# A change to a kernel

A Trainium2 kernel in raw Bass for eight cores. Each change is traced through the code before it is run; then its result is given, and at the end why.

## The inputs

From the reference program:

~~~python
D_MODEL = 1024
BATCH = 2
SEQ = 8192
DEPTH = 2
N_MEM = 256
D_A = D_MODEL // 2
D_B = D_MODEL // 2
A_KERNEL = 31
B_KERNEL = 3
D_EVEN_IN = 2 * D_A + 3 * D_B
CHUNK = 128
C_GROUPS = 8
D_C = D_MODEL
C_GROUP_DIM = D_C // C_GROUPS
XA_HEADS = 4
XA_HEAD_DIM = D_MODEL // XA_HEADS
D_FF = ((8 * D_MODEL // 3 + 255) // 256) * 256
N_EVEN = (DEPTH + 1) // 2
N_ODD = DEPTH // 2
RMS_EPS = 1e-6
LN_EPS = 1e-5
kernel_name = 'hybrid_conv_sgu_memxattn_encoder'
def setup_inputs(seed: int = 0) -> dict:
    key = jax.random.key(seed)
    ks = iter(jax.random.split(key, 40))
    def nrm(shape, scale):
        return jax.random.normal(next(ks), shape, jnp.float32) * scale
    def gain(shape):
        return 1.0 + 0.1 * jax.random.normal(next(ks), shape, jnp.float32)
    D = D_MODEL
    return {
        'x': nrm((BATCH, SEQ, D), 1.0),
        'mem': nrm((BATCH, N_MEM, D), 1.0),
        'g_mix': gain((DEPTH, D)),
        'g_xattn': gain((DEPTH, D)),
        'g_mem': gain((DEPTH, D)),
        'g_ffn': gain((DEPTH, D)),
        'g_final': gain((D,)),
        'ev_w_in': nrm((N_EVEN, D, D_EVEN_IN), D ** -0.5),
        'ev_a_conv_w': nrm((N_EVEN, A_KERNEL, D_A), A_KERNEL ** -0.5),
        'ev_a_conv_b': nrm((N_EVEN, D_A), 0.02),
        'ev_a_ln_g': gain((N_EVEN, D_A)),
        'ev_a_ln_b': nrm((N_EVEN, D_A), 0.02),
        'ev_b_conv_w': nrm((N_EVEN, B_KERNEL, D_B), B_KERNEL ** -0.5),
        'ev_b_conv_b': nrm((N_EVEN, D_B), 0.02),
        'ev_w_out': nrm((N_EVEN, D_A + D_B, D), (D_A + D_B) ** -0.5),
        'od_w_in': nrm((N_ODD, D, 2 * D_C), D ** -0.5),
        'od_c_ln_g': gain((N_ODD, D_C)),
        'od_c_ln_b': nrm((N_ODD, D_C), 0.02),
        'od_w_s': nrm((N_ODD, C_GROUPS, CHUNK, CHUNK), CHUNK ** -0.5),
        'od_b_s': gain((N_ODD, C_GROUPS, CHUNK)),
        'od_w_out': nrm((N_ODD, D_C, D), D_C ** -0.5),
        'xa_w_q': nrm((DEPTH, D, D), D ** -0.5),
        'xa_w_k': nrm((DEPTH, D, D), D ** -0.5),
        'xa_w_v': nrm((DEPTH, D, D), D ** -0.5),
        'xa_w_o': nrm((DEPTH, D, D), D ** -0.5),
        'ffn_w_gate': nrm((DEPTH, D, D_FF), D ** -0.5),
        'ffn_w_up': nrm((DEPTH, D, D_FF), D ** -0.5),
        'ffn_w_down': nrm((DEPTH, D_FF, D), D_FF ** -0.5),
    }
~~~

## The kernel

This version passes the check below. Parts that the changes do not touch are left out, as marked.

~~~python
import numpy as np
import concourse.bass as bass
import concourse.mybir as mybir
from contextlib import ExitStack
from concourse.bass_utils import run_bass_kernel_spmd
F32 = mybir.dt.float32
BF16 = mybir.dt.bfloat16
AF = mybir.ActivationFunctionType
ALU = mybir.AluOpType
NCORES = 8
D = 1024
KC = 8
SEQ = 8192
TCORE = 2048
TH = 1024
NHALF = 2
TT = 512
NTT = TH // TT
HALO = 16
XROWS = TH + 2 * HALO
NHX = 3 * HALO
# ... lines 22 to 31 left out
V_LAG, V_LAB, V_CBW, V_CBB, V_LCG, V_LCB, NV = 72, 76, 80, 92, 96, 104, 112
NPH = 8
CPB = 128 // NPH
NG = 512 // CPB
ML = TH // NPH
# ... lines 37 to 42 left out
class Tally:
    def __init__(self, sems, known):
        self.sems, self.known = sems, known
        self.count, self.moment = {}, {}
    def up(self, sem, *key, by=1):
        self.count[sem] = self.count.get(sem, 0) + by
        self.moment[(sem,) + key] = self.count[sem]
        return self.sems[sem], by
    def at(self, sem, *key):
# ... lines 52 to 59 stand in the diff
SEMS += [f"w{i}" for i in range(NS)] + [f"x{i}{k}" for i in range(4) for k in range(4)]
SEMS += [f"o{k}{i}" for i in range(4) for k in range(4)]
class Mem:
    def __init__(self, nc):
        self.nc = nc
        self.off = SB_BASE
        self.hbm()
        self.sbuf()
        self.ps = [nc.alloc_psum_tensor(f"ps{i}", [128, TT], F32) for i in range(8)]
    def sb(self, name, shape, dtype):
        n = 4 if dtype == F32 else 2
        for s in shape[1:]:
            n *= s
        off = (self.off + 31) // 32 * 32
        t = self.nc.alloc_sbuf_tensor_at(name, list(shape), dtype, offset=off)
        self.off = off + n
        assert self.off <= SB_LIMIT, (name, self.off)
        return t
# ... lines 78 to 97 left out
    def sbuf(self):
        sb = self.sb
        self.hb = [sb(f"hT{i}", [128, KC, TT], F32) for i in range(4)]
        h_end, self.off = self.off, self.off - 2 * KC * TT * 4
        self.wmx = [sb(f"wmx{i}", [128, 4, NSH, 128], BF16) for i in range(4)]
        assert self.off <= h_end
        self.off = h_end
        self.nT = sb("nT", [128, KC, TH], BF16)
        self.nTh = sb("nTh", [128, KC, NHX], BF16)
        self.aE = sb("aE", [128, 2, NPH, 2, 4], BF16)
        self.bE = sb("bE", [128, 4, 2], BF16)
        self.ident = sb("ident", [128, 128], F32)
        self.ones = sb("ones", [128, 128], BF16)
        self.identb = sb("identb", [128, 128], BF16)
        self.vec = sb("vec", [128, NV], F32)
        wt_off = (self.off + 31) // 32 * 32
        self.wt = sb("wt", [128, NG * NSH * NPH], BF16)
        self.mask = sb("mask", [128, CPB], BF16)
        self.mask32 = sb("mask32", [128, CPB], F32)
# ... lines 117 to 124 stand in the diff
        r0 = (self.off + 31) // 32 * 32
        self.rs = [sb(f"rs{i}", [128, TT], F32) for i in range(2)]
        r_end, self.off = self.off, r0
        self.pR = sb("pR", [128, 4, TT], BF16)
        assert self.off == r_end
        self.t32 = [sb(f"t{i}", [128, TT], F32) for i in range(4)]
        self.memnT = sb("memnT", [128, 2, KC, NMEM], BF16)
        self.sgb = sb("sgb", [128, 8, 128], F32)
        g_end, self.off = self.off, self.off - 8 * 128 * 4
        self.kT = sb("kT", [128, 4, NMEM], BF16)
        self.vT = sb("vT", [128, 4, NMEM], BF16)
        assert self.off == g_end
        self.small = sb("small", [128, 16], F32)
        self.epsc = sb("epsc", [128, 2], F32)
        u0 = self.off
        self.ac = sb("ac", [128, NPH, 512], F32)
        self.off -= NPH * 512 * 4
        self.hTh = sb("hTh", [128, KC, NHX], F32)
        self.off = u0
        self.mst = sb("mst", [128, KC, NMEM], F32)
        self.a_ext = sb("a_ext", [128, 2, NPH, 2, ME], BF16)
        a1 = self.off
        self.aP = sb("aP", [128, 2, 8, 2, ME], BF16)
        a2, self.off = self.off, a1
        self.yB = sb("yB", [128, 4, TH], BF16)
        self.off = a2
        self.b_ext = sb("b_ext", [128, 4, XROWS], BF16)
        w0 = self.off
        self.wm = [sb(f"wm{i}", [128, 4, NSH, 128], BF16) for i in range(NWM)]
        u_end = self.off
        self.off = w0 + 2 * 4 * NSH * 128 * 2
        self.yA = sb("yA", [128, 4, NPH, ML], BF16)
        assert self.off <= u_end
        self.off = u0
        self.y = sb("y", [128, KC, TH], BF16)
        self.v_ln = sb("v_ln", [128, 8, D], BF16)
        self.vg4 = sb("vg4", [128, 4, D], F32)
        l1_end, self.off = self.off, u0
        self.qk = sb("qk", [128, KC, 4 * NMEM], BF16)
        self.vo = sb("vo", [128, KC, D], BF16)
        self.pT = sb("pT", [128, KC, TH], BF16)
        self.off = u0
        self.hid = sb("hid", [128, FC, TH], BF16)
        self.off = max(self.off, l1_end)
        rsn1 = sb("rsn1", [128, TT], F32)
        self.sqacc = sb("sqacc", [128, TT], F32)
# ... lines 171 to 177 stand in the diff
    plan = []
    def slab(name, w, c0, cw, kc, done):
        rows = kc * 128
        plan.append((name, cw, kc, w[c0 * rows:(c0 + cw) * rows].rearrange("(p x) -> p x", p=128), done))
    for h in range(NHALF):
        last = 1 if h else -1
        slab(("va", h), m.ev_w_in, 0, 256, KC, ("av", h, 1, last))
        slab(("ga", h), m.ev_w_in, 512, 256, KC, ("ag", h, 1, last))
        slab(("vb", h), m.ev_w_in, 256, 256, KC, ("av", h, 3, last))
        slab(("gb", h), m.ev_w_in, 768, 256, KC, ("ag", h, 3, last))
        slab(("h", h), m.ev_w_in, 1024, 512, KC, ("bh", h, 3, last))
        slab(("c", h), m.ev_w_in, 2048, 512, KC, ("bc", h, 3, last))
        slab(("b", h), m.ev_w_in, 1536, 512, KC, ("gb", h, 3, 1))
        for i in range(2):
            slab(("o", h, i), m.ev_w_out, i * 512, 512, KC, ("oproj", h, 1, 4 * i + 3))
# ... lines 193 to 227 left out
        before = [x for x in dict.fromkeys(held[s:s + n]) if x is not None]
# ... lines 229 to 232 left out
class Program:
# ... lines 234 to 236 left out
        self.up, self.at = self.tally.up, self.tally.at
# ... lines 238 to 254 left out
    def load(self, e, *name):
        s, cw, kc, src, before = self.slabs[name]
        for done in before:
            e.wait_ge(*self.at(*done))
        e.dma_start(out=self.m.wbuf[:, s * WSLOT:s * WSLOT + kc * cw], in_=src).then_inc(*self.up(f"w{s}", name, by=16))
# ... lines 260 to 271 left out
    def psum(self, *name):
        return self.m.ps[self.place[name]]
    def temp(self, e, name, end, of=4):
        i = self.temp_i % of
        self.temp_i += 1
        if self.temp_end[i] is not None:
            e.wait_ge(*self.at(*self.temp_end[i]))
        self.temp_end[i] = end
        self.place[("t",) + name] = i
        return self.m.t32[i]
    def tbuf(self, *name):
        return self.m.t32[self.place[("t",) + name]]
# ... lines 284 to 298 left out
    def group(self, e, name, end, pairs, n=TT, split=None, ready=None):
        ps = self.bank(e, name, end)
        out = ps[:, 0:n] if split is None else ps[:, 0:n].rearrange("p (a b) -> p a b", a=split)
        for i, (l, r) in enumerate(pairs):
            for moment in ready[i] if ready is not None else ():
                e.wait_ge(*self.at(*moment))
            ins = e.matmul(out, lhsT=l, rhs=r, start=(i == 0), stop=(i == len(pairs) - 1))
        ins.then_inc(*self.up(*name))
# ... lines 307 to 334 left out
        return [("pTa" if self.by_act((s, c)) else "pTd", l, h, s, c) for c in (4 * tt + 2, 4 * tt + 3)]
    def tok(self, tt):
        return slice(tt * TT, (tt + 1) * TT)
    def normed(self, p, h, tt):
        return [[("nT", p, h, tt, k)] for k in range(KC)]
    def ph(self, t, tt):
        w = TT // NPH
        return t[:, :, tt * w:(tt + 1) * w]
    def yBq(self, j):
        return self.m.yB[:, j, :].rearrange("p (q m) -> p q m", q=NPH)
    def wm_of(self, h, q):
        return self.m.wmx[q - NWM] if h == 0 and q >= NWM else self.m.wm[q % NWM]
    def pe(self, e):
        e.wait_ge(*self.at("init", "ones"))
        for h in range(NHALF):
            self.pe_l0(e, h)
        for h in range(NHALF):
            self.pe_xa(e, 0, h)
        for h in range(NHALF):
# ... lines 354 to 360 left out
    def pe_square_sums(self, e, key, ks, n=TT):
        m = self.m
        for k in ks:
            if k == 0:
                self.bank(e, ("sum",) + key, ("ln",) + key, hold=True)
            q = m.sq[self.pe_sq % 4]
            self.pe_sq += 1
            e.wait_ge(*self.at("sq", *key, k))
            e.matmul(self.psum("sum", *key)[:, 0:n], lhsT=m.ones[:, :], rhs=q[:, 0:n], start=(k == 0),
                     stop=(k == KC - 1)).then_inc(*self.up("sum", *key, k))
# ... lines 371 to 378 left out
    def pe_total(self, e, p, h, step):
# ... lines 380 to 382 left out
        if u < 2 and s == 11:
            ps = self.bank(e, ("tot", p, h, u), ("tln", p, h, u), hold=True)
            e.wait_ge(*self.at("addp" if p == L1 else "add", p, h, u, 7))
            e.matmul(ps[:, :], lhsT=self.m.ones[:, :], rhs=self.m.sq[u][:, :], start=True,
                     stop=True).then_inc(*self.up("tot", p, h, u))
    def pe_l0(self, e, h):
        m, up, at = self.m, self.up, self.at
        first = h == 0
        def project(kind, end, slab, jl, j, tt, fresh=False):
            self.first_use(e, *slab)
            w = self.slab(*slab)
            if tt < 0:
                pairs = [(w[:, k, jl * 128:(jl + 1) * 128], m.nTh[:, k, :]) for k in range(KC)]
                ready = [[("nTh", k)] for k in range(KC)]
            else:
                pairs = [(w[:, k, jl * 128:(jl + 1) * 128], m.nT[:, k, self.tok(tt)]) for k in range(KC)]
                ready = self.normed(L0, h, tt)
            self.group(e, (kind, h, j, tt), (end, h, j, tt), pairs, NHX if tt < 0 else TT,
                       ready=ready if fresh else None)
# ... lines 402 to 407 left out
        def conv(u):
            e.wait_ge(*at(f"ar{u}", h))
            for x in range(4):
                q = 4 * u + x
                e.wait_ge(*at("wmd" if q == 7 and not first else "wm", h, q, 3))
                w = self.wm_of(h, q)
                ps = self.bank(e, ("conv", h, q), ("ac", h, q))
                for gl in range(4):
                    for d in range(NSH):
                        ins = e.matmul(ps[:, gl * ML:(gl + 1) * ML],
                                       lhsT=m.aP[:, u, 4 * (x % 2) + gl, x // 2, d:d + ML],
                                       rhs=w[:, gl, d, :], start=(d == 0), stop=(d == NSH - 1))
                ins.then_inc(*up("conv", h, q))
        def back(j, hq):
            ps = self.bank(e, ("back", h, j, hq), ("yA", h, j, hq))
            for i in range(4):
                if j == 0:
# ... lines 425 to 430 stand in the diff
                self.first_use(e, slab, h)
                w = self.slab(slab, h)
                groups.append(((kind, h, j, tt), (end, h, j, tt),
                               [(w[:, k, (j % 2) * 128:(j % 2 + 1) * 128], m.nT[:, k, self.tok(tt)]) for k in range(KC)]))
            self.groups_by_operand(e, groups, self.normed(L0, h, tt))
        if first:
# ... lines 437 to 441 left out
            side_by_side([("av", "aext", "va", 0), ("av", "aext", "va", 1)], 0)
# ... lines 443 to 468 left out
            if first:
                a_value(j, -1)
                a_gate(j, -1)
            elif j == 2:
                self.pe_square_sums(e, ("mem", 0), range(2, 6), NMEM)
        for j in range(4):
# ... lines 475 to 501 stand in the diff
            w, c = self.slab("o", h, mc // 4), slice((mc % 4) * 128, (mc % 4 + 1) * 128)
            pairs = [(w[:, 4 + j, c], self.ph(self.yBq(j), tt)) for j in range(4)]
            pairs += [(w[:, j, c], self.ph(m.yA[:, j, :, :], tt)) for j in range(4)]
            ready = [[("yB", h, j, tt)] for j in range(4)] + [[("yA", h, j, 1)] for j in range(4)]
            self.group(e, ("oproj", h, tt, mc), ("res", L0, h, tt, mc), pairs, split=NPH, ready=None if mc else ready)
            if n in (8, 12):
                self.pe_next_sum(e, nxt[n // 12])
    def pe_xa(self, e, l, h):
        m, up, at = self.m, self.up, self.at
        p = (XA0, XA1)[l]
        step = 0
        def memory(kind, slab, s, total=False):
# ... lines 514 to 516 left out
            for j in range(4):
                self.group(e, (kind, l, s, j), ("kvc", l, s, kind, j),
# ... lines 519 to 569 left out
        if h == 0:
            if l == 0:
                e.wait_ge(*at("memn", KC - 1, 1))
# ... lines 573 to 607 left out
        m, up, at = self.m, self.up, self.at
# ... lines 609 to 654 left out
    def pe_position_sums(self, e):
        m = self.m
        e.wait_ge(*self.at("ws", 0))
# ... lines 658 to 660 left out
        m, up, at = self.m, self.up, self.at
        step = 0
        for tt in range(NTT):
# ... lines 664 to 673 left out
        for tt in range(NTT):
# ... lines 675 to 696 left out
    def act(self, e):
        e.wait_ge(*self.at("init", "eps"))
        e.wait_ge(*self.at("vec", 0))
# ... lines 700 to 711 left out
    def act_square(self, e, key, k, src, n=TT):
        q = self.sqbuf(e, ("sum", *key, k))
        e.activation(out=q[:, 0:n], in_=src, func=AF.Square).then_inc(*self.up("sq", *key, k))
# ... lines 715 to 723 left out
    def act_rstd(self, e, key, end, n=TT):
        m = self.m
        t = self.temp(e, ("ln",) + key, ("rstd",) + key)
        e.wait_ge(*self.at("sum", *key, KC - 1))
        e.activation(out=t[:, 0:n], in_=self.psum("sum", *key)[:, 0:n], func=AF.Ln, scale=1.0 / D,
                     bias=m.epsc[:, 0:1]).then_inc(*self.up("ln", *key))
        r = self.rsbuf(e, key, end)
        e.wait_ge(*self.at("ln", *key))
        e.activation(out=r[:, 0:n], in_=t[:, 0:n], func=AF.Exp, scale=-0.5).then_inc(*self.up("rstd", *key))
    def act_stat(self, e, p, h, step):
# ... lines 734 to 738 left out
        if k < KC:
            if k == 0:
                if (p, h, u) != (XA0, 0, 0):
                    q = (p, h, 0) if u else ((p, 0, 1) if h else (p - 1, 1, 1))
                    e.wait_ge(*self.at("addp" if q[0] == L1 else "add", *q, 7))
            elif k > 2:
                e.wait_ge(*self.at("addp" if p == L1 else "add", p, h, u, k - 2))
            e.wait_ge(*self.at("res", *((p, 0) if h else (p - 1, 1)), u, k))
            out = m.sqacc if k == 0 else m.sqf[(k - 1) % 2]
            e.activation(out=out[:, :], in_=src[:, k, :], func=AF.Square).then_inc(*self.up("stq", p, h, u, k))
        elif k == 13:
            t = self.temp(e, ("ln", p, h, u), ("trs", p, h, u), of=2 if p == L1 else 4)
            e.wait_ge(*self.at("tot", p, h, u))
            e.activation(out=t[:, :], in_=self.psum("tot", p, h, u)[:, :], func=AF.Ln, scale=1.0 / D,
                         bias=m.epsc[:, 0:1]).then_inc(*self.up("tln", p, h, u))
            if (p, h) != (XA0, 0):
                e.wait_ge(*self.at("nT", p, h, u, KC - 1))
            e.wait_ge(*self.at("tln", p, h, u))
            e.activation(out=m.rsn[u][:, :], in_=t[:, :], func=AF.Exp, scale=-0.5).then_inc(*self.up("trs", p, h, u))
    def act_l0(self, e, h):
        m, up, at = self.m, self.up, self.at
        first = h == 0
# ... lines 761 to 763 left out
        def halo_square(k):
            if k == 0:
                e.wait_ge(*at("xh", 0))
            self.act_square(e, ("halo",), k, m.hTh[:, k, :], NHX)
        def mem_square(k):
            if k == 0:
                e.wait_ge(*at("mst", 0))
            self.act_square(e, ("mem", 0), k, m.mst[:, k, :], NMEM)
        def gate(j, tt):
            n = NHX if tt < 0 else TT
            t = self.temp(e, ("sig", h, j, tt), ("aext", h, j, tt))
            e.wait_ge(*at("ag", h, j, tt))
            e.activation(out=t[:, 0:n], in_=self.psum("ag", h, j, tt)[:, 0:n],
                         func=AF.Sigmoid).then_inc(*up("sig", h, j, tt))
        if first:
            e.activation(out=m.lsm[:, 0:1], in_=m.epsc[:, 0:1], func=AF.Ln).then_inc(*up("lsm", "table", 0))
# ... lines 780 to 787 left out
            e.activation(out=m.lsm[:, 0:1], in_=m.epsc[:, 0:1], func=AF.Ln).then_inc(*up("lsm", "table", 1))
# ... lines 789 to 793 left out
        else:
            self.sq_end[0], self.sq_end[1] = ("sum", "x", 2, KC - 1), ("sum", "x", 3, KC - 1)
            for j in range(4):
                gate(j, 0)
        for j in range(4):
# ... lines 799 to 802 left out
            if not first and j == 2:
                for k in range(2, 6):
                    mem_square(k)
            if first:
                gate(j, -1)
            if not first and j == 2:
# ... lines 809 to 814 stand in the diff
                t = self.temp(e, ("bt", h, j, tt), ("bext", h, j, tt))
# ... lines 816 to 847 stand in the diff
                    e.wait_ge(*at(f"x{i}{k // 2}", 0))
                    self.act_next_square(e, ("x", i), k, m.hb[i][:, k, :])
            for i in (2, 3):
                self.act_rstd(e, ("x", i), ("nT", L0, 1, i - 2, KC - 1))
        else:
            for tt in range(NTT):
                for k in range(KC):
                    e.wait_ge(*at("res", L0, 0, tt, k))
                    self.act_next_square(e, ("r", tt), k, m.hb[tt][:, k, :])
            for tt in range(NTT):
                self.act_rstd(e, ("r", tt), ("nT", XA0, 0, tt, KC - 1))
    def act_xa(self, e, l, h):
        m, up, at = self.m, self.up, self.at
        p = (XA0, XA1)[l]
        step = 0
        def memory(kind, dst, s, stat=False):
            nonlocal step
            for j in range(4):
# ... lines 866 to 871 left out
                e.activation(out=dst[:, j, :], in_=self.psum(kind, l, s, j)[:, 0:NMEM], func=AF.Copy,
                             scale=1.0 / 16.0 if kind == "kp" else 1.0).then_inc(*up("kvc", l, s, kind, j))
# ... lines 874 to 884 left out
        def scores(u):
# ... lines 886 to 891 left out
            for j in range(2):
                e.activation(out=m.pR[:, i, j * NMEM:(j + 1) * NMEM],
                             in_=self.psum("scr", l, h, *u)[:, j * NMEM:(j + 1) * NMEM], func=AF.Exp,
                             bias=m.lsm[:, 2 * i + j:2 * i + j + 1],
                             accum_out=m.lsm[:, 8 + 2 * i + j:9 + 2 * i + j]).then_inc(*up("exp", l, h, *u, j))
# ... lines 897 to 939 left out
    def act_ff(self, e, l, h):
        m, up, at = self.m, self.up, self.at
# ... lines 942 to 954 left out
        if p == FF1 and h == 1:
            order = self.last_order()
            for n, (s, part) in enumerate(order):
                tt, cols = self.part(part)
                if s == 0:
                    e.wait_ge(*(at("fin", 0, KC - 1) if tt else at("add", p, h, 1, KC - 1)))
                elif n > 3:
                    e.wait_ge(*at("fadd", *order[n - 2]))
                e.wait_ge(*at("res", p, h, part, s))
                q = m.sqf[n % 2] if s else self.final_acc(tt)
                e.activation(out=q[:, cols], in_=m.hb[2 + tt][:, s, cols], func=AF.Square).then_inc(*up("fsq", s, part))
                if s == KC - 1:
                    t = self.temp(e, ("fln", part), ("frs", part))
                    e.wait_ge(*at("fsum", part))
                    e.activation(out=t[:, cols], in_=self.psum("fsum", part)[:, 0:cols.stop - cols.start], func=AF.Ln,
                                 scale=1.0 / D, bias=m.epsc[:, 0:1]).then_inc(*up("fln", part))
                    e.wait_ge(*at("fln", part))
                    e.activation(out=m.rs[tt][:, cols], in_=t[:, cols], func=AF.Exp,
                                 scale=-0.5).then_inc(*up("frs", part))
# ... lines 974 to 979 left out
    def act_l1(self, e, h):
        m, up, at = self.m, self.up, self.at
        step = 0
        def factors(tt):
            e.wait_ge(*at("bnv", h, tt * 4 + 3))
            e.activation(out=m.small[:, 8:12], in_=m.small[:, 0:8].rearrange("p (c two) -> p c two", two=2)[:, :, 1],
                         func=AF.Ln, bias=m.epsc[:, 1:2]).then_inc(*up("lsr", h, tt, 0))
            e.wait_ge(*at("lsr", h, tt, 0))
            e.activation(out=m.small[:, 12:16], in_=m.small[:, 8:12], func=AF.Exp,
                         scale=-0.5).then_inc(*up("lsr", h, tt, 1))
        for tt in range(NTT):
# ... lines 991 to 1002 left out
        for tt in range(NTT):
# ... lines 1004 to 1012 left out
    def dve(self, e):
        m = self.m
        e.wait_ge(*self.at("init", "ident"))
        e.tensor_reduce(out=m.mask32[:, :], in_=m.ident[:, :].rearrange("p (a b) -> p b a", b=CPB),
                        axis=mybir.AxisListType.X, op=ALU.add).then_inc(*self.up("mask", 0))
        e.tensor_copy(out=m.identb[:, :], in_=m.ident[:, :]).then_inc(*self.up("identb", 0))
        e.wait_ge(*self.at("mask", 0))
        e.tensor_copy(out=m.mask[:, :], in_=m.mask32[:, :]).then_inc(*self.up("mask", 1))
        e.wait_ge(*self.at("vec", 0))
# ... lines 1022 to 1045 left out
    def dve_scale(self, e, p, h, tt, ks):
# ... lines 1047 to 1050 left out
        for k in ks:
            if k == 0:
                if self.nT_free(p, h, tt) is not None:
                    e.wait_ge(*self.at(*self.nT_free(p, h, tt)))
                e.wait_ge(*(self.at("rstd", *key) if early else self.at("trs", *((p, 0) if h else (p - 1, 1)), tt)))
            g = GCOL[p] + k
            e.scalar_tensor_tensor(out=m.nT[:, k, self.tok(tt)], in0=m.hb[2 * h + tt][:, k, :],
                                   scalar=m.vec[:, g:g + 1], in1=r[:, :], op0=ALU.mult,
                                   op1=ALU.mult).then_inc(*self.up("nT", p, h, tt, k))
    def dve_halo(self, e, ks):
        m = self.m
        r = m.rs[self.place["rs", "halo"]]
        for k in ks:
            if k == 0:
                e.wait_ge(*self.at("rstd", "halo"))
            e.scalar_tensor_tensor(out=m.nTh[:, k, :], in0=m.hTh[:, k, :], scalar=m.vec[:, V_GMIX + k:V_GMIX + k + 1],
                                   in1=r[:, 0:NHX], op0=ALU.mult, op1=ALU.mult).then_inc(*self.up("nTh", k))
    def dve_residual(self, e, p, h, tt, mc, *name, phased=False):
# ... lines 1069 to 1073 left out
        e.tensor_tensor(out=r, in0=r, in1=ps, op=ALU.add).then_inc(*self.up("res", p, h, tt, mc))
    def dve_stat(self, e, p, h, step):
# ... lines 1076 to 1080 left out
        e.wait_ge(*self.at("add", p, h, u, k - 1) if k > 1 else self.at("stq", p, h, u, 0))
        e.wait_ge(*self.at("stq", p, h, u, k))
        out = m.sqacc if k < KC - 1 else m.sq[u]
        e.tensor_tensor(out=out[:, :], in0=m.sqacc[:, :], in1=m.sqf[(k - 1) % 2][:, :],
                        op=ALU.add).then_inc(*self.up("add", p, h, u, k))
    def dve_l0(self, e, h):
        m, up, at = self.m, self.up, self.at
        first = h == 0
        def gated(j, tt):
            ps, t = self.psum("av", h, j, tt), self.tbuf("sig", h, j, tt)
            e.wait_ge(*at("av", h, j, tt))
            e.wait_ge(*at("sig", h, j, tt))
            body, edge = m.a_ext[:, j // 2, :, j % 2, :], m.aE[:, j // 2, :, j % 2, :]
# ... lines 1094 to 1103 left out
            ins.then_inc(*up("aext", h, j, tt))
        def short(j):
            for tt in (0, 1, -1) if first else (0, 1):
                ps, t = self.psum("bc", h, j, tt), self.tbuf("bt", h, j, tt)
                e.wait_ge(*at("bc", h, j, tt))
                e.wait_ge(*at("bt", h, j, tt))
                body, edge = m.b_ext[:, j, :], m.bE[:, j, :]
                if tt >= 0:
                    pieces = [(body, 1 + tt * TT, 0, TT)]
                    if first and tt == 1:
                        pieces.append((edge, 0, TT - 1, 1))
                else:
                    pieces = [(body, 0, HALO - 1, 1), (body, 1 + TH, HALO, 1), (edge, 1, 2 * HALO, 1)]
                for to, o0, i0, w in pieces:
                    ins = e.tensor_tensor(out=to[:, o0:o0 + w], in0=ps[:, i0:i0 + w], in1=t[:, i0:i0 + w],
                                          op=ALU.mult)
                ins.then_inc(*up("bext", h, j, tt))
        def conv(u):
            for x in range(4):
                q = 4 * u + x
                e.wait_ge(*at("conv", h, q))
                if q == 0:
                    e.wait_ge(*at("cab", 0))
                    if not first:
                        e.wait_ge(*at("memn", KC - 1, 1))
                    e.wait_ge(*at("aw0", h))
                    e.wait_ge(*at("aw1", h))
                e.tensor_tensor(
                    out=m.ac[:, :, q * 64:(q + 1) * 64].rearrange("p q (g c) -> p q g c", c=CPB),
                    in0=self.psum("conv", h, q)[:, :].rearrange("p (g q c) -> p q g c", g=4, c=CPB),
                    in1=m.cab[:, q * 64:(q + 1) * 64].rearrange("p (g c) -> p g c", c=CPB).unsqueeze(1).to_broadcast(
                        [128, NPH, 4, CPB]), op=ALU.add).then_inc(*up("ac", h, q))
                if q == 3 and not first:
                    self.build_block(e, h, 7, "wmd")
        def stats(u):
            e.wait_ge(*at("ac", h, 4 * u + 3))
            for q in range(NPH):
                e.bn_stats(out=m.lst[:, q, u * SD:(u + 1) * SD],
                           in_=m.ac[:, q, u * 256:(u + 1) * 256]).then_inc(*up("bns", h, u, q))
        def norm(qs):
            for q in qs:
                if q == 0:
                    e.wait_ge(*at("lsm", h, 1))
# ... lines 1147 to 1155 stand in the diff
                            op=ALU.mult).then_inc(*up("yB", h, j, tt))
        def memory(ks):
            r = m.rs[self.place["rs", "mem", 0]]
            for k in ks:
                if k == 0:
                    e.wait_ge(*at("rstd", "mem", 0))
                for l in range(2):
                    g = V_GMEM + l * 8 + k
                    e.scalar_tensor_tensor(out=m.memnT[:, l, k, :], in0=m.mst[:, k, :], scalar=m.vec[:, g:g + 1],
                                           in1=r[:, 0:NMEM], op0=ALU.mult, op1=ALU.mult).then_inc(*up("memn", k, l))
# ... lines 1166 to 1178 left out
        for j in range(4):
# ... lines 1180 to 1184 left out
            elif j % 2:
                u = j // 2
                e.wait_ge(*at("aw%d" % u, 0))
                e.wait_ge(*at("aext", 0, 3, -1))
                e.tensor_copy(out=m.a_ext[:, u, :, :, 0:2], in_=m.aE[:, u, :, :, 0:2])
                e.tensor_copy(out=m.a_ext[:, u, :, :, ME - 2:ME], in_=m.aE[:, u, :, :, 2:4]).then_inc(*up("edge", u))
            if not first and j == 2:
                memory((0,))
            if not first and j == 3:
                memory(range(5, 8))
        if not first:
# ... lines 1196 to 1222 stand in the diff
            if 11 <= n <= 13:
                self.dve_scale(e, *nxt, 0, {11: (0, 1), 12: (2, 3, 4), 13: (5, 6, 7)}[n])
            if n in (14, 15) and not first:
                self.dve_scale(e, XA0, 0, 1, range(2) if n == 14 else range(2, 5))
            self.dve_residual(e, L0, h, tt, mc, "oproj", h, tt, mc, phased=True)
            if n < 7:
# ... lines 1229 to 1235 left out
    def dve_next_add(self, e, key, ks):
        m = self.m
        for k in ks:
            e.wait_ge(*self.at("xadd", *key, k - 1) if k > 1 else self.at("xsq", *key, 0))
            e.wait_ge(*self.at("xsq", *key, k))
            if k == KC - 1 and key == ("x", 2):
                e.wait_ge(*self.at("sum", "x", 1, KC - 1))
            if k == KC - 1 and key == ("r", 0):
                e.wait_ge(*self.at("sum", "mem", 0, KC - 1))
            out = m.rsn[0] if k < KC - 1 else self.next_sq(key)
            e.tensor_tensor(out=out[:, :], in0=m.rsn[0][:, :], in1=self.tbuf("xsq", *key, k)[:, :],
                            op=ALU.add).then_inc(*self.up("xadd", *key, k))
    def dve_xa(self, e, l, h):
        m, up, at = self.m, self.up, self.at
# ... lines 1250 to 1253 left out
        def scale():
# ... lines 1255 to 1261 left out
        def query_keys(s):
            for c in range(1, KC, 2):
                e.wait_ge(*at("qkp", l, s, c))
                e.tensor_copy(out=m.qk[:, c, s * 512:(s + 1) * 512],
                              in_=self.psum("qkp", l, s, c)[:, :]).then_inc(*up("qkd", l, s, c))
        def values_out(s):
            for i in range(1, 8, 2):
                kk = 4 * s + i // 2
                e.wait_ge(*at("vop", l, s, i))
                e.tensor_copy(out=m.vo[:, kk, 512:1024],
                              in_=self.psum("vop", l, s, i)[:, :]).then_inc(*up("vod", l, s, i))
# ... lines 1273 to 1278 left out
        def inverse(u):
            i = self.slot(h, u)
            e.wait_ge(*at("exp", l, h, *u, 1))
            e.reciprocal(out=m.lsm[:, 16 + 2 * i:18 + 2 * i],
                         in_=m.lsm[:, 8 + 2 * i:10 + 2 * i]).then_inc(*up("rcp", l, h, *u))
# ... lines 1284 to 1344 left out
    def dve_ff(self, e, l, h):
        m, up, at = self.m, self.up, self.at
# ... lines 1347 to 1349 left out
        for s in range(6):
            for tt in range(NTT):
                for fl in range(4 if s < 5 else 2):
# ... lines 1353 to 1358 left out
                    e.tensor_tensor(out=m.hid[:, f, self.tok(tt)], in0=self.psum("up", l, h, f, tt)[:, :],
                                    in1=self.tbuf("silu", l, h, f, tt)[:, :],
                                    op=ALU.mult).then_inc(*up("hid", l, h, f, tt))
# ... lines 1362 to 1376 left out
    def dve_last(self, e):
        m, up, at = self.m, self.up, self.at
        order = self.last_order()
        def add(n):
# ... lines 1381 to 1389 left out
            e.tensor_tensor(out=out[:, cols], in0=acc[:, cols], in1=m.sqf[n % 2][:, cols],
                            op=ALU.add).then_inc(*up("fadd", s, part))
        for n, (s, part) in enumerate(order):
# ... lines 1393 to 1401 left out
            e.tensor_tensor(out=x, in0=x, in1=self.psum("down", 1, 1, s, part)[:, 0:cols.stop - cols.start],
                            op=ALU.add).then_inc(*up("res", FF1, 1, part, s))
# ... lines 1404 to 1406 left out
    def dve_finish(self, e, i, ks, part=0):
# ... lines 1408 to 1411 left out
        for k in ks:
            x = m.hb[i][:, k, cols]
            e.scalar_tensor_tensor(out=x, in0=x, scalar=m.vec[:, V_GFIN + k:V_GFIN + k + 1], in1=r[:, cols],
                                   op0=ALU.mult, op1=ALU.mult).then_inc(*self.up("fin", i, k) if part < 2 else self.up("fin", i, part, k))
    def dve_position_offsets(self, e):
        m = self.m
        e.wait_ge(*self.at("sgbd", 0))
        for g in range(8):
            if g % 4 == 0:
                e.wait_ge(*self.at("wsm", g // 4))
            e.scalar_tensor_tensor(out=m.sgb[:, g, :], in0=self.psum("wsm", g // 4)[:, (g % 4) * 128:(g % 4 + 1) * 128],
                                   scalar=m.vec[:, V_LCB + g:V_LCB + g + 1], in1=m.sgb[:, g, :], op0=ALU.mult,
                                   op1=ALU.add).then_inc(*self.up("sgb", g))
    def dve_l1(self, e, h):
        m, up, at = self.m, self.up, self.at
        def value_norm(c):
# ... lines 1428 to 1430 left out
            e.tensor_scalar(out=m.v_ln[:, c, :], in0=m.vg4[:, cc, :], scalar1=m.small[:, 2 * cc:2 * cc + 1],
                            scalar2=m.small[:, 12 + cc:13 + cc], op0=ALU.subtract,
                            op1=ALU.mult).then_inc(*up("vln", h, c))
        if h == 0:
            e.wait_ge(*at("sgb", 7))
        for tt in range(NTT):
# ... lines 1437 to 1449 left out
        for tt in range(NTT):
            for g in range(8):
                t1 = m.t32[2 + g % 2]
                e.wait_ge(*at("mix", h, tt, g))
                e.scalar_tensor_tensor(
# ... lines 1455 to 1458 left out
                    op1=ALU.add).then_inc(*up("t1", h, tt, g))
# ... lines 1460 to 1463 left out
                e.tensor_tensor(out=m.y[:, g, self.tok(tt)], in0=t1[:, :], in1=self.tbuf("ug", h, tt, g)[:, :],
                                op=ALU.mult).then_inc(*up("y", h, tt, g))
# ... lines 1466 to 1471 left out
    def build_block(self, e, h, q, sem):
        m = self.m
        w = self.wm_of(h, q)
        if h and q >= NWM:
            e.wait_ge(*self.at("conv", h, q - NWM))
        for gl in range(4):
            c0 = (q * 4 + gl) * NSH * NPH
            if gl or (q and sem == "wm"):
                e.wait_ge(*self.at(sem, h, q, gl - 1) if gl else self.at(sem, h, q - 1, 3))
            e.tensor_tensor(out=w[:, gl, :, :].rearrange("p d (q c) -> p (d q) c", c=CPB),
                            in0=m.mask[:, :].unsqueeze(1).to_broadcast([128, NSH * NPH, CPB]),
                            in1=m.wt[:, c0:c0 + NSH * NPH].unsqueeze(2).to_broadcast([128, NSH * NPH, CPB]),
                            op=ALU.mult).then_inc(*self.up(sem, h, q, gl))
    def pool(self, e):
        m, up, at = self.m, self.up, self.at
        e.memset(m.ident[:, :], 0.0).then_inc(*up("init", "zero"))
        e.wait_ge(*at("init", "zero"))
        e.affine_select(out=m.ident[:, :], in_=m.ident[:, :], pattern=[[-1, 128]], compare_op=ALU.not_equal, fill=1.0,
                        base=0, channel_multiplier=1).then_inc(*up("init", "ident"))
        e.memset(m.ones[:, :], 1.0).then_inc(*up("init", "ones"))
        e.memset(m.epsc[:, 0:1], RMS_EPS).then_inc(*up("init", "eps0"))
        e.memset(m.epsc[:, 1:2], LN_EPS).then_inc(*up("init", "eps"))
# ... lines 1494 to 1496 left out
        e.dma_start(out=m.w_sT[:, :, :], in_=m.od_w_s).then_inc(*up("ws", 0, by=16))
# ... lines 1498 to 1504 left out
    def pool_l0(self, e, h):
        m, up, at = self.m, self.up, self.at
        first = h == 0
        if first:
            e.wait_ge(*at("x01", 0))
        for name in ("va", "ga", "vb", "gb"):
            self.load(e, name, h)
        if first:
            e.wait_ge(*at("x13", 0))
            e.dma_start(out=m.wt[:, :], in_=m.convw).then_inc(*up("wt", 0, by=16))
        if first:
            self.load(e, "h", h)
            self.load(e, "c", h)
            e.wait_ge(*at("mask", 1))
            e.wait_ge(*at("wt", 0))
# ... lines 1520 to 1525 stand in the diff
                self.build_block(e, h, q, "wm")
            self.load(e, "h", h)
            self.load(e, "c", h)
            e.wait_ge(*at("nT", L0, 1, 1, KC - 1))
            for q in range(2, NWM):
# ... lines 1531 to 1549 stand in the diff
        self.load(e, "o", h, 1)
    def pool_attention_loads(self, e, l):
        for s in range(2):
            for name in ("k", "v", "q", "ao") if s else ("k", "v", "ao", "q"):
                self.load(e, name, l, s)
    def pool_ff_loads(self, e, l, h):
        for s in range(6):
            self.load(e, "fg", l, h, s)
            self.load(e, "fu", l, h, s)
        for s in range(8):
            self.load(e, "fd", l, h, s)
    def pool_l1(self, e, h):
        m, up, at = self.m, self.up, self.at
        for name in ("sv", "su"):
            for s in range(2):
                self.load(e, name, h, s)
        for u in range(2):
            for k in range(1, KC):
# ... lines 1568 to 1570 left out
                e.tensor_tensor(out=out[:, :], in0=m.sqacc[:, :], in1=m.sqf[(k - 1) % 2][:, :],
                                op=ALU.add).then_inc(*up("addp", L1, h, u, k))
        for s in range(2):
            self.load(e, "so", h, s)
    def sp(self, e):
        m, up, at = self.m, self.up, self.at
# ... lines 1577 to 1580 left out
        def rearranged(h):
            for u in range(2):
                e.wait_ge(*(at("edge", u) if h else at("aext", h, 2 * u + 1, -1)))
# ... lines 1584 to 1587 left out
                            in_=m.aD[u].rearrange("p (c g) x -> (p c) (g x)", g=8)).then_inc(*up(f"ar{u}", h, by=16))
        e.dma_start(out=m.vec[:, :], in_=m.vecs).then_inc(*up("vec", 0, by=16))
        tokens(0)
        e.dma_start(out=m.hTh[:, :, :].rearrange("p k c -> p (k c)"), in_=m.xh_in).then_inc(*up("xh", 0, by=16))
        self.wait_slab(e, "ga", 0)
        tokens(1)
        e.dma_start(out=m.cab[:, :], in_=m.lnc[1, 0:512].partition_broadcast(128)).then_inc(*up("cab", 0, by=16))
# ... lines 1595 to 1601 stand in the diff
        rearranged(1)
        e.wait_ge(*at("vop", 0, 1, 7))
        e.dma_start(out=m.sgb[:, :, :].rearrange("p g q -> p (g q)"),
                    in_=m.lnc[0, :].partition_broadcast(128)).then_inc(*up("sgbd", 0, by=16))
        for i in range(3):
            for k in range(0, KC, 2):
                e.wait_ge(*at("fin", i, k + 1))
# ... lines 1609 to 1621 left out
def build_pass(known):
    nc = bass.Bass("TRN2", target_bir_lowering=False)
    m = Mem(nc)
    with ExitStack() as st:
        sems = {n: st.enter_context(nc.semaphore(n)) for n in SEMS}
# ... lines 1627 to 1656 left out
def _host_inputs(inp):
# ... lines 1658 to 1660 left out
    vec = np.zeros((128, NV), np.float32)
# ... lines 1662 to 1703 left out
    for c in range(NCORES):
# ... lines 1705 to 1716 left out
        xh = np.concatenate([xin[0, :, TH:], xin[1, :, TH + HALO:]], axis=1).reshape(KC, 128, NHX)
# ... lines 1718 to 1721 left out
def kernel(**inputs):
    nc = _get_program()
    in_maps = _host_inputs(inputs)
    res = run_bass_kernel_spmd(nc, in_maps, core_ids=list(range(NCORES)))
# ... lines 1726 to 1731 left out
~~~

## The check

Each version is built for the chip and then run in the instruction-level simulator with its race detector on. The run must end, and the outputs must be finite and agree with the reference within bounds. A version can fail by a data race, a semaphore race, a deadlock, NaN or inf, wrong values, a read of memory that it has not written, or a refusal by the build. The simulator fills memory that was never written with NaN and refuses most reads of bytes that still belong to an earlier tile.

## Change 1, to the kernel above

~~~diff
--- before.py
+++ after.py
@@ -52,8 +52,8 @@
         if self.known is None:
             return self.sems[sem], 1
         return self.sems[sem], self.known[(sem,) + key]
-SEMS = """init diag mask vec cab wt mst sgbd ws xh sq sum ln rstd nT nTh memn av ag sig aext bh bc bt bext
- conv ac bna lsm acn back yA cv gb cvt yB oproj res wm wmd
+SEMS = """init mask vec cab wt mst sgbd ws xh sq sum ln rstd nT nTh memn av ag sig aext bh bc bt bext
+ conv ac bna lsm acn back yA gb cvt tap yB oproj res wm wmd
  kp kv kvc qkp qka qkd vop voa vod identb scr exp nmx rcp pnm ptr pTa pTd xproj stq add addp bns tot tln trs
  gate up silu hid down wsm sgb lv gel bnv lsr vln mix u ug t1 y lproj
  fadd edge fsq fsum fln frs fin xsq xadd aw0 aw1 ar0 ar1""".split()
@@ -117,8 +117,8 @@
         self.cab = sb("cab", [128, 512], F32)
         self.lst = sb("lst", [128, NPH, 2 * SD], F32)
         self.lsm = sb("lsm", [128, 32], F32)
-        diag_off = (self.off + 31) // 32 * 32
-        self.diagB = sb("diagB", [128, 4, 3, 128], BF16)
+        sqf_off = (self.off + 31) // 32 * 32
+        self.off = sqf_off + TT * 4
         self.w_sT = sb("w_sT", [128, 8, 128], BF16)
         self.wbuf = sb("wbuf", [128, NS * WSLOT], BF16)
         self.sq = [sb(f"sq{i}", [128, TT], BF16) for i in range(4)]
@@ -171,7 +171,7 @@
         self.off = max(self.off, u_end)
         self.rsn = [sb("rsn0", [128, TT], F32), rsn1]
         self.sqf = []
-        for i, o in enumerate((wt_off, diag_off)):
+        for i, o in enumerate((wt_off, sqf_off)):
             self.off = o
             self.sqf.append(sb(f"sqf{i}", [128, TT], F32))
 def weight_plan(m):
@@ -425,6 +425,9 @@
                     e.wait_ge(*at("acn", h, 4 * hq + i))
                 ins = e.transpose(ps[:, i * ML:(i + 1) * ML], m.ac[:, 4 * hq + i, j * 128:(j + 1) * 128], m.ident[:, :])
             ins.then_inc(*up("back", h, j, hq))
+        def b_gate(j, tts):
+            for tt in tts:
+                project("gb", "yB", ("b", h), j, j, tt)
         def side_by_side(items, tt):
             groups = []
             for kind, end, slab, j in items:
@@ -475,27 +478,19 @@
             for tt in (0, 1, -1) if first else (0, 1):
                 project("bh", "bt", ("h", h), j, j, tt)
                 project("bc", "bext", ("c", h), j, j, tt)
-            if j == 1 and not first:
-                conv(0)
-        if first:
-            conv(0)
-        conv(1)
-        e.wait_ge(*at("diag", 3))
-        for tt in range(NTT):
-            for j in range(4):
-                if tt == 0:
-                    e.wait_ge(*at("bext", h, j, -1 if first else 1))
-                    if not first:
-                        e.wait_ge(*at("edge", 2))
-                self.group(e, ("cv", h, j, tt), ("cvt", h, j, tt),
-                           [(m.diagB[:, j, k, :], m.b_ext[:, j, tt * TT + k:tt * TT + k + TT]) for k in range(3)])
-                if tt == 1 and j in (1, 2):
-                    back(0, j - 1)
-                    back(1, j - 1)
-                project("gb", "yB", ("b", h), j, j, tt)
-                if tt == 1 and j in (1, 2):
-                    back(2, j - 1)
-                    back(3, j - 1)
+            if j:
+                b_gate(j - 1, (0, 1))
+            if j in (1, 2):
+                conv(j - 1)
+        b_gate(2, (0, 1))
+        back(0, 0)
+        back(1, 0)
+        b_gate(3, (0,))
+        back(2, 0)
+        back(3, 0)
+        b_gate(3, (1,))
+        for j in range(4):
+            back(j, 1)
         nxt = (("x", 2), ("x", 3)) if first else (("r", 0), ("r", 1))
         for n, (tt, mc) in enumerate(self.by_slab()):
             self.first_use(e, "o", h, mc // 4)
@@ -809,6 +804,12 @@
                 mem_square(6)
                 mem_square(7)
                 self.act_rstd(e, ("mem", 0), ("memn", KC - 1, 1), NMEM)
+        def middle_tap(j, tt):
+            t = self.temp(e, ("cvt", h, j, tt), ("yB", h, j, tt))
+            e.wait_ge(*at("bext", h, j, tt))
+            e.activation(out=t[:, :], in_=m.b_ext[:, j, tt * TT + 1:tt * TT + 1 + TT], func=AF.Identity,
+                         scale=m.vec[:, V_CBW + 3 * j + 1:V_CBW + 3 * j + 2],
+                         bias=m.vec[:, V_CBB + j:V_CBB + j + 1]).then_inc(*up("cvt", h, j, tt))
         for j in range(4):
             for tt in (0, 1, -1) if first else (0, 1):
                 n = NHX if tt < 0 else TT
@@ -816,32 +817,27 @@
                 e.wait_ge(*at("bh", h, j, tt))
                 e.activation(out=t[:, 0:n], in_=self.psum("bh", h, j, tt)[:, 0:n],
                              func=AF.Copy).then_inc(*up("bt", h, j, tt))
+                if j and tt >= 0:
+                    middle_tap(j - 1, tt)
         e.wait_ge(*at("bna", h, NPH - 1))
         e.activation(out=m.lsm[:, 16:24], in_=m.lsm[:, 0:16].rearrange("p (q two) -> p q two", two=2)[:, :, 1],
                      func=AF.Ln, bias=m.epsc[:, 1:2]).then_inc(*up("lsm", h, 0))
         e.wait_ge(*at("lsm", h, 0))
         e.activation(out=m.lsm[:, 24:32], in_=m.lsm[:, 16:24], func=AF.Exp, scale=-0.5).then_inc(*up("lsm", h, 1))
-        def conv_bias(j, tt):
-            t = self.temp(e, ("cvt", h, j, tt), ("yB", h, j, tt))
-            e.wait_ge(*at("cv", h, j, tt))
-            e.activation(out=t[:, :], in_=self.psum("cv", h, j, tt)[:, :], func=AF.Identity,
-                         bias=m.vec[:, V_CBB + j:V_CBB + j + 1]).then_inc(*up("cvt", h, j, tt))
         def swish(j, hq):
             e.wait_ge(*at("back", h, j, hq))
             e.activation(out=m.yA[:, j, 4 * hq:4 * hq + 4, :],
                          in_=self.psum("back", h, j, hq)[:, :].rearrange("p (q m) -> p q m", m=ML), func=AF.Silu,
                          scale=m.vec[:, V_LAG + j:V_LAG + j + 1],
                          bias=m.vec[:, V_LAB + j:V_LAB + j + 1]).then_inc(*up("yA", h, j, hq))
-        for j in range(4):
-            conv_bias(j, 0)
-        conv_bias(0, 1)
-        for j in range(4):
-            swish(j, 0)
-        conv_bias(1, 1)
+        swish(0, 0)
+        swish(1, 0)
+        middle_tap(3, 0)
+        swish(2, 0)
+        swish(3, 0)
+        middle_tap(3, 1)
         for j in range(4):
             swish(j, 1)
-        conv_bias(2, 1)
-        conv_bias(3, 1)
         if first:
             for i in (2, 3):
                 for k in range(KC):
@@ -1147,9 +1143,24 @@
                 e.tensor_scalar(out=m.ac[:, q, :], in0=m.ac[:, q, :], scalar1=m.lsm[:, 2 * q:2 * q + 1],
                                 scalar2=m.lsm[:, 24 + q:25 + q], op0=ALU.subtract,
                                 op1=ALU.mult).then_inc(*up("acn", h, q))
+        def outer_taps(j):
+            e.wait_ge(*at("bext", h, j, -1 if first else 1))
+            if not first:
+                e.wait_ge(*at("edge", 2))
+            for k in (0, 2):
+                for tt in range(NTT):
+                    t = self.tbuf("cvt", h, j, tt)
+                    e.wait_ge(*at("tap", h, j, tt, 0) if k else at("cvt", h, j, tt))
+                    e.scalar_tensor_tensor(out=t[:, :], in0=m.b_ext[:, j, tt * TT + k:tt * TT + k + TT],
+                                           scalar=m.vec[:, V_CBW + 3 * j + k:V_CBW + 3 * j + k + 1], in1=t[:, :],
+                                           op0=ALU.mult, op1=ALU.add).then_inc(*up("tap", h, j, tt, k))
+        def gated_taps(j):
+            outer_taps(j)
+            for tt in range(NTT):
+                mixed(j, tt)
         def mixed(j, tt):
             e.wait_ge(*at("gb", h, j, tt))
-            e.wait_ge(*at("cvt", h, j, tt))
+            e.wait_ge(*at("tap", h, j, tt, 2))
             e.tensor_tensor(out=self.ph(self.yBq(j), tt),
                             in0=self.psum("gb", h, j, tt)[:, :].rearrange("p (m q) -> p q m", q=NPH),
                             in1=self.tbuf("cvt", h, j, tt)[:, :].rearrange("p (m q) -> p q m", q=NPH),
@@ -1196,27 +1207,25 @@
             e.wait_ge(*at("bext", 0, 3, -1))
             e.tensor_copy(out=m.b_ext[:, :, 0:1], in_=m.bE[:, :, 0:1])
             e.tensor_copy(out=m.b_ext[:, :, 1 + TH:2 + TH], in_=m.bE[:, :, 1:2]).then_inc(*up("edge", 2))
-        for j in range(4):
-            short(j)
-            if j == 1 and not first:
-                conv(0)
-                stats(0)
-        if first:
-            conv(0)
+        short(0)
+        short(1)
+        gated_taps(0)
+        conv(0)
+        short(2)
+        stats(0)
+        gated_taps(1)
         conv(1)
-        if first:
-            stats(0)
         stats(1)
         for q in range(NPH):
             if q == 0:
                 e.wait_ge(*at("bns", h, 1, NPH - 1))
             e.bn_aggr(out=m.lsm[:, 2 * q:2 * q + 2],
                       in_=m.lst[:, q, :].rearrange("p (a b) -> p a b", b=SD)).then_inc(*up("bna", h, q))
-        for j in range(4):
-            mixed(j, 0)
-            norm(((0, 1), (2, 3, 4, 5), (6, 7), ())[j])
-        for j in range(4):
-            mixed(j, 1)
+        short(3)
+        norm(range(4))
+        gated_taps(2)
+        norm(range(4, 8))
+        gated_taps(3)
         nxt = (L0, 1) if first else (XA0, 0)
         keys = (("x", 2), ("x", 3)) if first else (("r", 0), ("r", 1))
         for n, (tt, mc) in enumerate(self.by_slab()):
@@ -1520,6 +1529,8 @@
             e.wait_ge(*at("nT", L0, 0, 1, KC - 1))
             for q in range(NWM):
                 self.build_block(e, h, q, "wm")
+                if q == 2:
+                    self.load(e, "b", h)
         else:
             e.wait_ge(*at("conv", 0, 7))
             for q in range(2):
@@ -1531,19 +1542,14 @@
                 if q == 2:
                     e.wait_ge(*at("oproj", 0, 1, 7))
                 self.build_block(e, h, q, "wm")
+            self.load(e, "b", h)
         if first:
             self.build_block(e, h, NWM, "wm")
         e.wait_ge(*at("aw1", h))
-        self.load(e, "b", h)
         self.load(e, "o", h, 0)
         if first:
             for q in range(NWM + 1, 8):
                 self.build_block(e, h, q, "wm")
-            e.wait_ge(*at("vec", 0))
-            for j in range(4):
-                e.tensor_tensor(out=m.diagB[:, j, :, :], in0=m.ident[:, :].unsqueeze(1).to_broadcast([128, 3, 128]),
-                                in1=m.vec[:, V_CBW + j * 3:V_CBW + (j + 1) * 3].unsqueeze(2).to_broadcast([128, 3, 128]),
-                                op=ALU.mult).then_inc(*up("diag", j))
         else:
             for q in range(NWM, 7):
                 self.build_block(e, h, q, "wm")
@@ -1595,7 +1601,7 @@
         rearranged(0)
         e.wait_ge(*at("conv", 0, 7))
         tokens(2)
-        e.wait_ge(*at("yB", 0, 3, 0))
+        e.wait_ge(*at("gb", 0, 3, 0))
         tokens(3)
         e.wait_ge(*at("back", 0, 3, 1))
         e.dma_start(out=m.mst[:, :, :].rearrange("p k m -> p (k m)"), in_=m.mem).then_inc(*up("mst", 0, by=16))
~~~

### Trace

1. The diff in order.
   - SEMS: drops `diag` and `cv`, adds `tap`.
   - `Mem.sbuf`: `diagB` (4·3·128·2 = 3072 bytes) is replaced by a 2048-byte hole at `sqf_off`; `sqf[1]` sits on it.
   - PE: `b_gate` is added, the `diagB` matmuls go, and `b_gate`, `conv` and `back` get a new order.
   - ACT: `conv_bias` becomes `middle_tap`, reading `b_ext` and writing a `t32` buffer; its place among the swish calls changes.
   - DVE: `outer_taps` and `gated_taps` are added, `mixed` waits on `tap`, and the whole order of `short`, `conv`, `stats`, `norm` changes.
   - Pool: slab `b` is loaded earlier, the `diagB` build goes.
   - SP: `tokens(3)` waits on `gb(0,3,0)` instead of `yB(0,3,0)`.

2. Semaphores and space. No printed line still uses `diag`, `cv` or `diagB`. SBUF use falls by 1024 bytes in this place. `sqf[1]` needs `TT * 4` = 2048 bytes and the hole has 2048. `tap` is raised only by DVE, in the order (j, k, tt), and each wait uses the recorded count. The removed `diag` wait also stood for `vec` on Pool, but ACT and DVE have their own `at("vec", 0)` waits. This closes.

3. Operands of the taps. `middle_tap` has a `[128,1]` scale and bias, both taken from `vec`, and swish already passes that form. The Trainium skill states that ACTIVATE takes scale and bias as immediates or per-partition pointers. The column `V_CBW + 3*j + k` matches the removed `V_CBW + j * 3` slice. For tt=0 the middle tap reads columns 1..512, and for tt=1 columns 513..1024; `short` writes exactly `1 + tt * TT` onward before `bext(h,j,tt)`. Outer taps reach columns 0 and 1025, covered by `bext(h,j,-1)` in the first half and by `edge(2)` in the second. The k=2 tap waits on tap k=0 of the same buffer. This closes.

4. Temporaries, first half: can four `t32` slots deadlock? From a relative slot 0 the ACT allocations are bt00, bt01, bt0-1, bt10, cvt00, bt11, cvt01, bt1-1, bt20, cvt10, bt21, cvt11, bt2-1, bt30, cvt20, bt31, cvt21, bt3-1, cvt30, cvt31. bt20 takes the slot of cvt00 and waits for `yB(0,0,0)`. DVE gives that in `gated_taps(0)`, after `short(1)`, whose last operand bt1-1 was made before bt20. bt30 waits `yB(0,1,0)`, given in `gated_taps(1)`, after `short(2)`. cvt30 waits `yB(0,2,0)`, given in `gated_taps(2)`, after `norm(range(4))`, which needs `lsm(h,1)`, issued on ACT before cvt30. There is no cycle.

5. Banks. The allocator's body is left out; under plain rotation over eight, the PE order conv0-3, six groups of j=2, gb(1,0), gb(1,1), conv4-7, six of j=3, gb(2,0), gb(2,1), back... puts bh(3,1) on the bank of gb(1,0), freed by `yB(0,1,0)` in `gated_taps(1)`, ahead of `conv(1)` on DVE. back(0,1) lands on gb(2,0), freed by `gated_taps(2)`, before the second `norm`. No cycle appears.

6. Slab `b` and Pool. NS and the slot search are left out. The two slabs loaded just before `b` are `h` and `c`, and if `b` evicted `h` its wait on `bh(h,3,last)` would meet PE needing `b` at j=1. The printed lines do not show a ring that small, so no fault is claimed. In the second half Pool loads `b` before building blocks from NWM on, whose wait on `conv(1, q - NWM)` needs PE past `b_gate(0)`; that order is right.

7. SP. `tokens(3)` refills `hb[3]`, which shares bytes with `wmx`. SP has already waited `conv(0,7)`, after which PE no longer reads `wmx`. `mst` over `ac` still waits `back(0,3,1)`, now the last transpose of the half. This closes.

8. `yB` is now written much earlier, so its bytes matter:
   `self.aP = sb("aP", [128, 2, 8, 2, ME], BF16)`
   `a2, self.off = self.off, a1`
   `self.yB = sb("yB", [128, 4, TH], BF16)`.
   `yB` starts at the same offset as `aP`. `yB[:, j, :]` is 1024·2 = 2048 bytes, so j=0 has bytes 0..2047 and j=1 2048..4095. One `u` of `aP` is 16·ME·2 bytes, and since conv reads `d:d + ML` with ML = 128, ME is at least 128 and that is at least 4096. Hence `yB` j=0 and j=1 lie inside `aP[:, 0]`, the input of `conv(0)`.

9. Who orders the `yB` j=0 write after the reads by `conv(0)`? In the old DVE order all `mixed` calls followed `conv(0)` and `conv(1)`, whose waits on `at("conv", h, q)` covered every read of `aP`. The new order is `short(0)`, `short(1)`, `gated_taps(0)`, `conv(0)`. Inside `gated_taps(0)`, `mixed(0, 0)` waits `at("gb", h, 0, 0)` and `at("tap", h, 0, 0, 2)`, then writes `yBq(0)`.

10. Does `gb` imply conv? On PE, at j=1 the lines are `b_gate(j - 1, (0, 1))`, then `conv(j - 1)`. gb(0,0) is raised before the first matmul of `conv(0)`. The tap chain comes from `bext`, `cvt` and DVE itself, none of which waits for conv. Nor can DVE's own wait do it: DVE reaches its first `at("conv", h, 0)` only after the write.

11. Which reads collide? `conv(0)` with x=0 reads `m.aP[:, 0, 0..3, 0, d:d + ML]`, beginning at byte 0. `yB` j=0 covers bytes 0..2047, so those operands are overwritten. PE waits on `ar0` before reading, which says nothing about `yB`. The copy that fills `aP` under `ar0` is in partly omitted lines, but the PE read alone is enough. The Trainium skill says in its architecture page that engines run in parallel and unsynchronised access to the same memory is a hazard; no semaphore stands between this DVE write and PE's reads.

12. The other `yB` writes. `gated_taps(1)` follows DVE's `conv(0)`, which waited conv 0..3, and j=1 ends at byte 4095, inside u=0. `gated_taps(2)` and `gated_taps(3)` follow `conv(1)`. Only j=0 is uncovered, in both halves.

13. Ranking. The unordered DVE write to `yB` j=0 against the `aP` reads of `conv(0)` is present on every schedule, already in the first half. Wrong convolution values would follow from it, but the race detector meets the pair first. No deadlock was found that would precede it. The forecast is a data race.

Verdict before the run: it fails with a data race (chance of passing: 4 in 100).

### Result

The version read memory that it had not written, or went out of bounds.

~~~text
RuntimeError: Attempt to read data for sbuf tensor aP_88 (id: 51) accessed memory that's potentially conflicting with
  - yB_89 (line 74, 
~~~

## Trying a fix

Steps 8 to 11 already found this fault. The message puts `aP_88` (id 51) on the read side and `yB_89` as the conflicting tensor; its line number 74 belongs to `yB_89`, and the rest is cut. The repair orders `mixed(0, 0)` after the four `conv` waits.

~~~diff
--- before.py
+++ after.py
@@ -1210,6 +1210,6 @@
         short(0)
         short(1)
+        conv(0)
         gated_taps(0)
-        conv(0)
         short(2)
         stats(0)
~~~

DVE now waits for `conv` 0 to 3 before it writes `yB` j=0, so every read of `aP[:, 0]` is over. No count or space changes. PE reaches `conv(0)` after only two `gb` banks are held, and `bt20` may wait for `yB(0,0,0)` while DVE needs nothing of it, so no cycle appears. The remaining risk is a hidden one: slab `o` is loaded before later `wm` blocks, and its slot wait rests on left-out lines. Chance of passing: 80 in 100.

The patched version passed the check.

The run bears out the missing order: with `conv(0)` ahead of `gated_taps(0)` on DVE the check passes, though the patched version was not run on a chip. The patch cures the fault. It gives up DVE's taps for j = 0 before the waits on `conv` 0 to 3. Only `mixed` writes `yB`, so `outer_taps(0)` could have stayed ahead of `conv(0)`. The forecast's risk about slab `o` did not show.

## Why change 1 failed

The check states the deciding rule: the simulator refuses most reads of bytes that still belong to an earlier tile.

In the kernel before the change every `mixed` followed DVE's waits on all eight `conv` groups.

A chip would likely be harmed too (not run): the Trainium skill calls unsynchronised access to the same memory a real hazard, and where DVE's write lands before PE's reads the convolution would take gate products as inputs.

The trace in hindsight. Steps 8 to 11 reached the cause; step 13 chose the wrong report. It says "the race detector meets the pair first", which no step tested.

The check as printed also names a refusal in the simulator. Running the order forward would have pointed to it: `gb(0,0)` completes, DVE may write `yB` j = 0, and PE still has its four conv groups to issue. Once the write has landed, the reads of the group x = 0, which start at byte 0, meet another tensor's bytes, so that refusal was the report to weigh against a data race.

Step 4 also tested the temporaries for the first half only, though the second half has fewer `bt` allocations and a different rotation. Its slot numbers recount correctly.

Step 5's PE order is incomplete: `b_gate(j - 1, (0, 1))` at j = 3 already issues `gb(2,0)` and `gb(2,1)`, and `b_gate(2, (0, 1))` after the loop issues them again. Under the same rotation `bh(3,1)` still takes the bank of `gb(1,0)`, but `back(3,0)` takes the bank of the first `gb(2,0)` and `back(0,1)` that of the second. Both wait for `yB(0,2,0)`, which `gated_taps(2)` gives, so no cycle follows; the patched version repeats the groups too.

To carry over. When a reordering moves a write to an aliased buffer ahead of the wait that covered the old tenant's readers, look for reads still to come after the write: in this check such a read can be refused as another tensor's bytes before any race is reported.
